# A change to a kernel

A Trainium2 kernel in raw Bass. Each change is traced through the code before it is run; then its result is given, and at the end why.

## The inputs

From the reference program:

~~~python
D_MODEL = 1024
BATCH = 1
SEQ = 512
DEPTH = 1
D_MIX = D_MODEL
MLSTM_WIDTH = D_MIX // 2
N_MLSTM_HEADS = 4
HEAD_DIM = MLSTM_WIDTH // N_MLSTM_HEADS
POOL_WIDTH = D_MIX - MLSTM_WIDTH
POOL_WINDOWS = (2, 4, 8, 16)
N_POOL_GROUPS = len(POOL_WINDOWS)
POOL_GROUP_DIM = POOL_WIDTH // N_POOL_GROUPS
CONV_WIDTH = 4
CHUNK = 64
D_FF = 2816
EPS = 1e-6
OFF_QK = 0
OFF_V = 2 * MLSTM_WIDTH
OFF_O = 3 * MLSTM_WIDTH
OFF_G = 4 * MLSTM_WIDTH
OFF_P = OFF_G + 2 * N_MLSTM_HEADS
D_IN_PROJ = OFF_P + POOL_WIDTH
kernel_name = "hymba_mlstm_pool_macaron"
_drawn_inputs = setup_inputs
def setup_inputs(seed: int = 0) -> dict:
    key = jax.random.key(seed)
    ks = jax.random.split(key, 24)
    nrm = lambda k, shape, scale: jax.random.normal(k, shape, jnp.float32) * scale
    gain = lambda k, shape: 1.0 + 0.1 * jax.random.normal(k, shape, jnp.float32)
    col_scale = jnp.ones((D_IN_PROJ,), jnp.float32).at[OFF_G:OFF_P].set(0.1)
    w_in = nrm(ks[5], (DEPTH, D_MODEL, D_IN_PROJ), D_MODEL ** -0.5) * col_scale
    b_i = nrm(ks[6], (DEPTH, N_MLSTM_HEADS), 0.1)
    b_f = jnp.linspace(3.0, 6.0, N_MLSTM_HEADS, dtype=jnp.float32)[None, :] + nrm(ks[7], (DEPTH, N_MLSTM_HEADS), 0.1)
    return {
        "x": nrm(ks[0], (BATCH, SEQ, D_MODEL), 1.0),
        "ffn1_norm": gain(ks[1], (DEPTH, D_MODEL)),
        "ffn1_w_gate": nrm(ks[2], (DEPTH, D_MODEL, D_FF), D_MODEL ** -0.5),
        "ffn1_w_up": nrm(ks[3], (DEPTH, D_MODEL, D_FF), D_MODEL ** -0.5),
        "ffn1_w_down": nrm(ks[4], (DEPTH, D_FF, D_MODEL), D_FF ** -0.5),
        "mix_norm": gain(ks[8], (DEPTH, D_MODEL)),
        "w_in": w_in,
        "b_gates": jnp.concatenate([b_i, b_f], axis=-1),
        "conv_w": nrm(ks[9], (DEPTH, CONV_WIDTH, 2 * MLSTM_WIDTH), CONV_WIDTH ** -0.5),
        "conv_b": nrm(ks[10], (DEPTH, 2 * MLSTM_WIDTH), 0.01),
        "mh_norm": gain(ks[11], (DEPTH, MLSTM_WIDTH)),
        "pool_w": nrm(ks[12], (DEPTH, N_POOL_GROUPS, POOL_GROUP_DIM, POOL_GROUP_DIM), POOL_GROUP_DIM ** -0.5),
        "pool_scale": gain(ks[13], (DEPTH, POOL_WIDTH)),
        "w_out": nrm(ks[14], (DEPTH, D_MIX, D_MODEL), D_MIX ** -0.5),
        "ffn2_norm": gain(ks[15], (DEPTH, D_MODEL)),
        "ffn2_w_gate": nrm(ks[16], (DEPTH, D_MODEL, D_FF), D_MODEL ** -0.5),
        "ffn2_w_up": nrm(ks[17], (DEPTH, D_MODEL, D_FF), D_MODEL ** -0.5),
        "ffn2_w_down": nrm(ks[18], (DEPTH, D_FF, D_MODEL), D_FF ** -0.5),
        "final_norm": gain(ks[19], (D_MODEL,)),
    }
def setup_inputs(seed=0):
    import zlib
    import numpy as np
    out = dict(_drawn_inputs(seed))
    spreads = {}
    factors = {'conv_b': 24.57}
    for name, (base, spread) in spreads.items():
        noise = np.random.default_rng([zlib.crc32(name.encode()), seed]).standard_normal(out[name].shape)
        drawn = base * np.exp(spread * noise) if base else spread * noise
        out[name] = __import__('jax').numpy.asarray(drawn.astype(out[name].dtype))
    for name, factor in factors.items():
        out[name] = (out[name] * factor).astype(out[name].dtype)
    return out
~~~

## The kernel

This version passes the check below. Parts that the changes do not touch are left out, as marked.

~~~python
from contextlib import ExitStack
import numpy as np
import concourse.bass as bass
from concourse import mybir
F32 = mybir.dt.float32
F32R = mybir.dt.float32r
I32 = mybir.dt.int32
ALU = mybir.AluOpType
ACT = mybir.ActivationFunctionType
P = 128
T = 512
D = 1024
KD = D // P
FF = 2816
FB = FF // P
HEADS = 4
TB = T // P
EPS = 1e-6
ROOT_EPS = 1e-3
K_SCALE = float(P) ** -0.5
WINDOWS = (2, 4, 8, 16)
MAXWIN = 16
TINY = 1e-37
RSQRT_SEED = float(0x5F1FFFF9)
RSQRT_A, RSQRT_B = 0.703952253, 2.38924456
UNIT = 8 * P
SLOTS = 4
RAWS = 2
DN_UNITS = 3
PLAIN = (4, 2)
NSP = (FB - PLAIN[0], FB - PLAIN[1])
SB = (0, NSP[0])
UPP1 = 0
DN1 = UPP1 + 2 * PLAIN[0]
MIX = DN1 + DN_UNITS * KD
QK_UNIT = [MIX + i for i in (1, 2, 3, 4, 6, 7, 9, 10)]
V_UNIT = [MIX + i for i in (5, 8, 11, 12)]
O_UNIT = MIX + 13
PL_UNIT = O_UNIT + HEADS
WO_UNIT = PL_UNIT + HEADS
UPP2 = WO_UNIT + KD
DN2 = UPP2 + 2 * PLAIN[1]
N_UNITS = DN2 + DN_UNITS * KD
SUP = (N_UNITS, N_UNITS + 2 * NSP[0])
AFTER = (DN1, DN2)
N_ROWS = N_UNITS + 2 * (NSP[0] + NSP[1])
PLAIN_BANKS = ((0, 1), (2, 3), (4, 5), (6, 1))
HALF = T // 2
KH = KD // 2
# ... lines 50 to 56 stand in the diff
STEPS = 10
LAST_STEPS = 4
IDLE = 4
FIRST_DVE = 5
HSTEPS = STEPS + 1
MEAN_AT = (4, 5, 4, 4, 4)
V_GAIN = 0
V_CONVW = V_GAIN + 4 * KD
V_CONVB = V_CONVW + 4 * KD
V_MH = V_CONVB + KD
V_PSC = V_MH + HEADS
V_BG = V_PSC + HEADS
V_MEAN_D = V_BG + 1
V_MEAN_H = V_MEAN_D + 1
V_INV = V_MEAN_H + 1
V_EPS = V_INV + HEADS * MAXWIN
N_VEC = V_EPS + 1
S_OFF = {0: 0, 1: 512, 3: 896, 2: 1024}
S_COLS = 1280
def build_layer(nc, weights, pool_w, x_t, vecs, consts, neg_rows, root_rows, norm_rows, out):
    ctx = ExitStack()
    with ctx:
        def sb(name, shape, dt=F32):
            return ctx.enter_context(nc.sbuf_tensor(name, shape, dt))
        def sem(name):
            return ctx.enter_context(nc.semaphore(name))
        raw = sb("raw", [P, RAWS, UNIT])
        sums = sb("sums", [P, 4, T])
        w_hi = sb("w_hi", [P, SLOTS, UNIT], F32R)
        w_lo = sb("w_lo", [P, SLOTS, UNIT], F32R)
        x = sb("x", [P, KD, T])
        xg_hi = sb("xg_hi", [P, KD, T], F32R)
        xg_lo = sb("xg_lo", [P, KD, T], F32R)
        act_hi = sb("act_hi", [P, FB, T], F32R)
        act_lo = sb("act_lo", [P, FB, T], F32R)
        QK, VB, SC, PO, PW = 0, 8, 12, 15, 17
        work = sb("work", [P, 5, T])
        rinv = sb("rinv", [P, T])
        vec = sb("vec", [P, N_VEC])
        ident = sb("ident", [P, P])
        ones = sb("ones", [P, P])
        mask = sb("mask", [P, P])
        rcol = sb("rcol", [P, TB])
        ycol = sb("ycol", [P, TB])
        tcol = sb("tcol", [P, TB])
# ... lines 102 to 108 left out
        with ExitStack() as ffn_only:
            xe_hi = ffn_only.enter_context(nc.sbuf_tensor("xe_hi", [P, 3, KH, HALF], F32R))
            xe_lo = ffn_only.enter_context(nc.sbuf_tensor("xe_lo", [P, 3, KH, HALF], F32R))
# ... lines 112 to 118 left out
        ps = ctx.enter_context(nc.psum_tensor("ps", [P, 8, T], F32))
# ... lines 120 to 122 left out
        g_half = (work[:, 0, 0:HALF], work[:, 0, HALF:T])
        u_half = (work[:, 1, 0:HALF], work[:, 1, HALF:T])
        p1_sb = (work[:, 2, 0:HALF], work[:, 2, HALF:T])
        p5_sb = (work[:, 3, 0:HALF], work[:, 3, HALF:T])
        u2_sb = (work[:, 4, 0:HALF], work[:, 4, HALF:T])
        b1_sb = sums[:, 1]
        tt = sums[:, 2:4].rearrange("p a n -> p (a n)")
        ps_a = ps[:, 7, 0:HALF]
        ps_b = (ps[:, 4, 0:HALF], ps[:, 5, 0:HALF])
        ps_c = (ps[:, 6, 0:HALF], ps[:, 0, 0:HALF])
# ... lines 133 to 135 left out
        y_half = [t[:].rearrange("p k n -> p (k n)").rearrange("p (d n) -> p d n", n=HALF) for t in (sums, raw)]
# ... lines 137 to 149 left out
        v_bank = (0, 7, 5, 6)
        def proj_bank(i):
            return (1 + i) % 2
        raw_in = [sem(f"raw_in{i}") for i in range(RAWS)]
        x_in = [sem(f"x_in{i}") for i in range(KD)]
        first_in = [sem(f"first_in{i}") for i in range(KD)]
        vec_in, const_in, pw_in, stored = sem("vec_in"), sem("const_in"), sem("pw_in"), sem("stored")
        zero_hi, first_hi, first_lo = sem("zero_hi"), sem("first_hi"), sem("first_lo")
        early_hi, early_lo, half_used = sem("early_hi"), sem("early_lo"), sem("half_used")
        hi_made, lo_made, unit_used = sem("hi_made"), sem("lo_made"), sem("unit_used")
        x_new, xhi_made, xg_made = sem("x_new"), sem("xhi_made"), sem("xg_made")
        sq_made, ssq_made, ssq_zero = sem("sq_made"), sem("ssq_made"), sem("ssq_zero")
        ms_made, rep_made, rinv_made = sem("ms_made"), sem("rep_made"), sem("rinv_made")
        col_step = sem("col_step")
        gate_scaled, silu_made = sem("gate_scaled"), sem("silu_made")
        prod_made, act_hi_made, act_made = sem("prod_made"), sem("act_hi_made"), sem("act_made")
        b1_made, t_step, t_hi_made, te_made, b11_made = sem("b1_made"), sem("t_step"), sem("t_hi_made"), sem("te_made"), sem("b11_made")
        blk_in = [sem(f"blk_in{i}") for i in range(4)]
        s_made = {i: sem(f"s{i}_made") for i in (1, 2, 3, 4)}
        f_hi = {i: sem(f"f_hi{i}") for i in PLACE}
        f_lo = {i: sem(f"f_lo{i}") for i in PLACE}
        p_done = {i: sem(f"p_done{i}") for i in PLACE}
        p1_copied, p5_copied, u2_copied = sem("p1_copied"), sem("p5_copied"), sem("u2_copied")
        c11_made, c12_made, c22_made = sem("c11_made"), sem("c12_made"), sem("c22_made")
        y_scaled = sem("y_scaled")
        u_made, conv0, conv_step, conv_done = sem("u_made"), sem("conv0"), sem("conv_step"), sem("conv_done")
        qk_silu, qk_hi_made, qk_made = sem("qk_silu"), sem("qk_hi_made"), sem("qk_made")
        g_sum = sem("g_sum")
        g_dve, g_act, cm_made, cols_made = sem("g_dve"), sem("g_act"), sem("cm_made"), sem("cols_made")
        v_hi_made, v_made = sem("v_hi_made"), sem("v_made")
        o_scaled, o_made = sem("o_scaled"), sem("o_made")
        neg_out = sem("neg_out")
        neg_made, r_diag_made, e_made = sem("neg_made"), sem("r_diag_made"), sem("e_made")
        r_in = [sem(f"r_in{i}") for i in range(2)]
        sc_made, p_made, p_hi_made, p_split = sem("sc_made"), sem("p_made"), sem("p_hi_made"), sem("p_split")
        ks_step, ks_made = sem("ks_step"), sem("ks_made")
        num_made, sqn_made, t1_made, ms_h = sem("num_made"), sem("sqn_made"), sem("t1_made"), sem("ms_h")
        hcol_step, h_turned, hm_made = sem("hcol_step"), sem("h_turned"), sem("hm_made")
        half_made, qsq_made = sem("half_made"), sem("qsq_made")
        norm_turned, norm_out, norm_in = sem("norm_turned"), sem("norm_out"), sem("norm_in")
        turn_made, root_out, root_in = sem("turn_made"), sem("root_out"), [sem(f"root_in{i}") for i in range(2)]
        mix_hi_made, mix_made = sem("mix_hi_made"), sem("mix_made")
        pu_made, win_step, pool_step, pool_done = sem("pu_made"), sem("win_step"), sem("pool_step"), sem("pool_done")
        pool_hi_made, pool_made, pm_made = sem("pool_hi_made"), sem("pool_made"), sem("pm_made")
        pw_hi_made, pw_made, pmx_hi, pmx_made = sem("pw_hi_made"), sem("pw_made"), sem("pmx_hi"), sem("pmx_made")
# ... lines 195 to 200 stand in the diff
            return vec[:, col:col + 1]
        def f32(ap):
            return ap.bitcast(F32)
        def gate_columns(unit, part):
            return unit.rearrange("p (k n) -> p k n", n=P)[:, :, part * P // 2:(part + 1) * P // 2]
        def plain_x(k, part):
            spare, own = (act_hi, xg_hi) if part == 0 else (act_lo, xg_lo)
            return spare[:, XP + k] if k < KH else own[:, k]
        def factor(i, par, p):
            h = PLACE[i] + (par if i == 4 else 0)
            s = (AFTER[p] + h // 2) % SLOTS
            at = slice((h % 2) * T, (h % 2 + 1) * T)
            return w_hi[:, s, at], w_lo[:, s, at]
        def block_of(p, j):
            return raw[:, (AFTER[p] + j // 2) % RAWS, (j % 2) * T:(j % 2 + 1) * T]
        def first_w(tensor, k):
            return tensor[:, 0:SLOTS, k * P:(k + 1) * P]
        def first_high(k):
            if k == 0:
                return zero_hi, 1
            return (first_hi, k) if k < KD - SLOTS else (hi_made, k - KD + SLOTS + 1)
        def loads_of(n):
            return n // RAWS - 1
        @block.sync
        def _(sp):
            def load(n, k):
                sp.dma_start(raw[:, k % RAWS], weights[bass.ds(n, 1)].rearrange("a p n -> p (a n)")
                             ).then_inc(raw_in[k % RAWS], 16)
            for k in range(KD):
                if k == 0:
                    sp.dma_start(x[:, k], x_t[k * P:(k + 1) * P]).then_inc(x_in[k], 16)
                sp.dma_start(first4[:, k], weights[k // 2, :, (k % 2) * T:(k % 2 + 1) * T]).then_inc(first_in[k], 16)
                if k > 0:
                    sp.dma_start(x[:, k], x_t[k * P:(k + 1) * P]).then_inc(x_in[k], 16)
            load(SLOTS, SLOTS)
            load(SLOTS + 1, SLOTS + 1)
            def load_block(p, s, j):
                n = SUP[p] + 2 * s + j // 2
                at = slice((j % 2) * T, (j % 2 + 1) * T)
                sp.dma_start(block_of(p, j), weights[bass.ds(n, 1), :, at].rearrange("a p n -> p (a n)")
                             ).then_inc(blk_in[j], 16)
            def strassen_blocks(p):
                q = AFTER[p]
                sp.wait_ge(lo_made, q - 1)
                load_block(p, 0, 0)
# ... lines 246 to 273 left out
            def spread_norm(i):
# ... lines 275 to 278 left out
                sp.dma_start(rinv[:], norm_rows[i:i + 1].partition_broadcast(P)).then_inc(norm_in, 16)
# ... lines 280 to 282 left out
                sp.dma_start(r_all[h % 2], neg_rows[h:h + 1].partition_broadcast(P)).then_inc(r_in[h % 2], 16)
            def unit(n):
                sp.wait_ge(lo_made, n - RAWS + 1)
                load(n, n)
            units(DN1 + RAWS, MIX + 6)
            spread_norm(0)
            units(MIX + 6, MIX + 15)
            sp.wait_ge(neg_made, 1)
            sp.dma_start(neg_rows, neg_m).then_inc(neg_out, 16)
            sp.wait_ge(neg_out, 16)
            spread_row(0)
            unit(MIX + 15)
            unit(MIX + 16)
            sp.wait_ge(qk_made, 2 * HEADS)
            spread_row(1)
            sp.wait_ge(e_made, 1)
            spread_row(2)
            unit(MIX + 17)
            unit(MIX + 18)
            sp.wait_ge(e_made, 2)
            spread_row(3)
            def spread_root(h):
                sp.wait_ge(turn_made, h + 1)
                sp.dma_start(root_rows[h].rearrange("(b p) -> b p", p=P), turned[0:TB]).then_inc(root_out, 16)
                sp.wait_ge(root_out, 16 * (h + 1))
                if h >= 2:
                    sp.wait_ge(hm_made, h - 1)
                sp.dma_start(root[:, h % 2], root_rows[h:h + 1].partition_broadcast(P)).then_inc(root_in[h % 2], 16)
            spread_root(0)
            unit(MIX + 19)
            spread_root(1)
            unit(MIX + 20)
            spread_root(2)
            unit(MIX + 21)
            unit(MIX + 22)
            spread_root(3)
            units(MIX + 23, DN2)
            strassen_blocks(1)
            units(DN2 + RAWS, N_UNITS)
            for a in range(2):
                for i, (d, n) in enumerate(LAST_STORES if a == 1 else STORES):
                    if a == 1:
                        sp.wait_ge(y_made, i + 1)
                    else:
                        sp.wait_ge(yb_made, min(d + n, FIRST_DVE))
# ... lines 328 to 334 stand in the diff
                pe.matmul(acc, hi, m_hi, start=first, stop=False)
                pe.matmul(acc, hi, m_lo, start=False, stop=False)
                return pe.matmul(acc, lo, m_hi, start=False, stop=last)
            def weight(n, tile):
                s = n % SLOTS
                return w_hi[:, s, tile * P:(tile + 1) * P], w_lo[:, s, tile * P:(tile + 1) * P]
            def column_block(n, seen, acc, before=None, m_hi=xg_hi, m_lo=xg_lo, plain=False, halves=False):
                if halves:
                    pe.wait_ge(early_lo, 1)
                else:
                    pe.wait_ge(lo_made, seen + 1)
                for k in range(KD):
                    if halves and k == KH:
                        pe.wait_ge(lo_made, seen + 1)
                    if before is not None:
                        before(k)
                    hi, lo = (plain_x(k, 0), plain_x(k, 1)) if plain else (m_hi[:, k], m_lo[:, k])
                    mm = three_passes(acc, *weight(n, k), hi, lo, k == 0, k == KD - 1)
                mm.then_inc(unit_used, 1)
            def first_units():
                for k in range(KD - 1):
                    pe.wait_ge(xhi_made, k + 1)
                    pe.wait_ge(*first_high(k))
                    for n in range(SLOTS):
                        pe.matmul(ps[:, n], weight(n, k)[0], plain_x(k, 0), start=k == 0, stop=False)
                    pe.wait_ge(*((first_lo, k + 1) if k < KD - SLOTS else (lo_made, k - KD + SLOTS + 1)))
                    for n in range(SLOTS):
                        pe.matmul(ps[:, n], weight(n, k)[1], plain_x(k, 0), start=False, stop=False)
                    pe.wait_ge(xg_made, k + 1)
                    for n in range(SLOTS):
                        mm = pe.matmul(ps[:, n], weight(n, k)[0], plain_x(k, 1), start=False, stop=False)
                        if k == KH - 1 and n == 0:
                            mm.then_inc(half_used, 1)
                pe.wait_ge(const_in, 16 * 3)
                for k in range(KD - 1, KD):
                    pe.wait_ge(xg_made, k + 1)
                    pe.wait_ge(lo_made, k - KD + SLOTS + 1)
                    mean_columns(0)
                    for n in range(SLOTS):
                        mm = three_passes(ps[:, n], *weight(n, k), plain_x(k, 0), plain_x(k, 1), False, True)
                        mm.then_inc(unit_used, 1)
            def spread_columns(dst, blocks):
                for tb in blocks:
                    mm = pe.matmul(dst[:, tb * P:(tb + 1) * P], ycol[:, tb:tb + 1].broadcast_to([P, P]), ident[:],
                                   start=True, stop=True)
# ... lines 380 to 386 left out
            def replicate(stage):
                pe.wait_ge(col_step, STEPS * (stage + 1))
                spread_columns(ps_rep, range(TB)).then_inc(rep_made, 1)
            def turn_norm(stage):
                pe.wait_ge(col_step, STEPS * (stage + 1))
                pe.transpose(ps[0:TB, 7, 0:P], ycol[:], ident[:]).then_inc(rep_made, 1)
            def ffn_up(base, p, stage, mean_at, rep_at):
# ... lines 394 to 412 left out
                def moving(i, k):
# ... lines 414 to 416 left out
                    at = slice(HALF, T) if i in (3, 5) else slice(0, HALF)
# ... lines 418 to 487 left out
            def last_blocks():
# ... lines 489 to 507 left out
                def spread_half(a):
                    pe.wait_ge(col_step, STEPS * 4 + LAST_STEPS * a)
                    spread_columns(ps[:, 6], range(2 * a, 2 * a + 2)).then_inc(rep_made, 1)
# ... lines 511 to 514 left out
                for a in range(2):
                    at = slice(a * HALF, (a + 1) * HALF)
                    for f in range(FB):
# ... lines 518 to 524 left out
                        mm = three_passes(ps[:, 3 + 2 * a, 0:HALF], *weight(n, f % KD), act_hi[:, f, at], act_lo[:, f, at],
# ... lines 526 to 686 left out
            for _ in range(WARMUPS):
                pe.matmul(ps_rep[:, 0:HALF], zeros[:, 0:P], zeros[:, 0:HALF], start=True, stop=True)
# ... lines 689 to 697 left out
        def _(act):
            act.dma_start(vec[:], vecs).then_inc(vec_in, 16)
            act.preload_act_table_set("silu_and_others")
            def split_hi(k, seen, loads, first=False):
# ... lines 702 to 704 left out
                if k == MIX:
                    act.activation(gate_columns(w_hi[:, k % SLOTS], 0), gate_columns(raw[:, k % RAWS], 0), ACT.Copy
                                   ).then_inc(hi_made, 1)
                else:
                    act.activation(w_hi[:, k % SLOTS], raw[:, k % RAWS], ACT.Copy).then_inc(hi_made, 1)
            def prep_x(d, stage):
# ... lines 711 to 714 left out
                if stage < 3:
                    hi = xg_hi[:, d] if stage == 1 else plain_x(d, 0)
                    act.activation(hi, x[:, d], ACT.Copy, scale=scalar_of(V_GAIN + stage * KD + d)
# ... lines 718 to 723 left out
            def terms_first(p, k):
                if k > 0:
                    act.wait_ge(t_step, 4 * (p * KH + k))
                act.activation(b1_sb, x[:, k], ACT.Copy, scale=scalar_of(V_GAIN + 2 * p * KD + k)).then_inc(b1_made, 1)
            def terms_hi(p, k):
                act.wait_ge(t_step, 4 * (p * KH + k) + 1)
                act.activation(xg_hi[:, k, HALF:T], tt[:, 0:HALF], ACT.Copy).then_inc(t_hi_made, 1)
                act.wait_ge(t_step, 4 * (p * KH + k) + 4)
                act.activation(xe_hi[:, :, k], tt[:, HALF:].rearrange("p (a n) -> p a n", n=HALF), ACT.Copy
                               ).then_inc(t_hi_made, 1)
            def own_block(p):
                act.wait_ge(xg_made, KD * 2 * p + KH)
                act.activation(xg_hi[:, 0:KH, 0:HALF], f32(act_hi[:, XP:FB, 0:HALF]), ACT.Copy).then_inc(b11_made, 1)
                act.activation(xg_lo[:, 0:KH, 0:HALF], f32(act_lo[:, XP:FB, 0:HALF]), ACT.Copy).then_inc(b11_made, 1)
            def ffn_up(base, p, stage):
                q = AFTER[p]
                def hi_of(i, s, par):
# ... lines 741 to 748 left out
                    act.activation(factor(i, par, p)[0], src, ACT.Copy).then_inc(f_hi[i], 1)
# ... lines 750 to 752 left out
                def act_high(f):
                    act.wait_ge(prod_made, f + (p * FB + 1))
                    hi = act_hi[:, bass.ds(f, 1)].rearrange("p a n -> p (a n)")
                    act.activation(hi, u_full, ACT.Copy).then_inc(act_hi_made, 1)
                def split_after(j):
# ... lines 758 to 763 left out
                    act.activation(w_hi[:, n % SLOTS], raw[:, n % RAWS], ACT.Copy).then_inc(hi_made, 1)
                def iteration(s, par, head=False, tail=False):
                    act.wait_ge(p_done[1], s + (SB[p] + 1))
                    act.activation(p1_sb[par], ps_b[par], ACT.Copy).then_inc(p1_copied, 1)
# ... lines 768 to 772 left out
                    act.activation(p5_sb[par], ps_c[par], ACT.Copy).then_inc(p5_copied, 1)
# ... lines 774 to 784 left out
                    act.activation(u2_sb[par], ps_b[par], ACT.Copy).then_inc(u2_copied, 1)
# ... lines 786 to 801 left out
                if p == 0:
# ... lines 803 to 805 left out
                    act.activation(w_hi[:, 0, 0:T], raw[:, 0, 0:T], ACT.Copy).then_inc(early_hi, 1)
# ... lines 807 to 812 left out
                    act.activation(w_hi[:, 0, T:], raw[:, 0, T:], ACT.Copy).then_inc(hi_made, 1)
# ... lines 814 to 845 left out
                    silu(PLAIN[p] - 1)
                    hi_of(7, 0, 0)
                    hi_of(4, 0, 0)
                    act_high(PLAIN[p] - 1)
                iteration(0, 0, head=True)
                iteration(1, 1)
                with act.Fori(1, NSP[p] // 2 - 1) as it:
                    iteration(it * 2, 0)
                    iteration(it * 2 + 1, 1)
                iteration(NSP[p] - 2, 0)
                iteration(NSP[p] - 1, 1, tail=True)
                silu(FB - 1)
                split_after(2)
                act_high(FB - 1)
                split_after(3)
            def out_blocks(base, per, stage):
                for d in range(KD):
                    for i in range(per):
                        n = base + per * d + SLOTS + i
                        if n < N_UNITS:
                            split_hi(n, n, loads_of(n))
                    if stage == 3 and d == KD - 1:
                        last_gains()
                        continue
                    prep_x(d, stage)
                    square_x(d, stage)
                    if stage == 2 and d >= KH:
                        if d == KH:
                            own_block(1)
                        else:
                            terms_hi(1, d - KH - 1)
                        terms_first(1, d - KH)
                    if stage == 3:
                        act.wait_ge(sq_made, KD * stage + d - FIRST_SQ + 1)
                        act.activation(x[:, d], x[:, d], ACT.Copy, scale=scalar_of(V_GAIN + 3 * KD + d)
                                       ).then_inc(gained, 1)
            def last_gains():
                for a in range(2):
                    at = slice(a * HALF, (a + 1) * HALF)
                    act.wait_ge(last_sq, a + 1)
                    if a == 1:
                        act.wait_ge(ms_made, 5)
                        act.activation(acol[:, 2:4], ps_rep[:, 2:4], ACT.Sqrt, bias=vec[:, V_EPS:V_EPS + 1]
                                       ).then_inc(root_made, 1)
                    act.activation(x[:, KD - 1, at], x[:, KD - 1, at], ACT.Copy,
                                   scale=scalar_of(V_GAIN + 4 * KD - 1)).then_inc(gained, 1)
                    if a == 0:
                        act.preload_act_table_set("sqrt_and_others")
            def turn_norm_out(i):
                act.wait_ge(rep_made, i + 2)
                if i >= 1:
                    act.wait_ge(root_out, 16 * HEADS)
                act.activation((turned, mask)[i][0:TB], ps[0:TB, 7, 0:P], ACT.Copy).then_inc(norm_turned, 1)
            def mixer():
                nxt = [MIX + SLOTS]
                def split_next():
                    split_hi(nxt[0], nxt[0], loads_of(nxt[0]))
                    nxt[0] += 1
                split_next()
                act.preload_act_table_set("natural_log_exp_and_others")
                turn_norm_out(0)
                fr = slice(32, 32 + HEADS)
                act.wait_ge(g_dve, 1)
                act.activation(arena[fr, 1], arena[fr, 0], ACT.Abs, bias=vec[fr, V_BG:V_BG + 1]).then_inc(g_act, 1)
                act.wait_ge(g_act, 1)
                act.activation(arena[fr, 1], arena[fr, 1], ACT.Exp, scale=-1.0).then_inc(g_act, 1)
                act.wait_ge(g_act, 2)
                act.activation(arena[fr, 1], arena[fr, 1], ACT.Ln, bias=ones[fr, 0:1]).then_inc(g_act, 1)
                def finish_qk(i):
                    h, is_k = i // 2, i % 2
                    act.wait_ge(conv_done, i + 1)
                    act.activation(work[:, 2 + i % 2], work[:, 2 + i % 2], ACT.Silu).then_inc(qk_silu, 1)
                    act.wait_ge(qk_silu, i + 1)
                    act.activation(act_hi[:, QK + h + HEADS * is_k], work[:, 2 + i % 2], ACT.Copy,
                                   scale=K_SCALE if is_k else 1.0).then_inc(qk_hi_made, 1)
                pending = None
                for n in range(MIX + 1, V_UNIT[2]):
                    if n in QK_UNIT:
                        i = QK_UNIT.index(n)
                        act.wait_ge(u_made, i + 1)
                        if i >= 2:
                            act.wait_ge(qk_made, i - 1)
                        b = i // 2 + HEADS * (i % 2)
                        act.activation(work[:, 2 + i % 2], work[:, i % 2], ACT.Identity,
                                       bias=scalar_of(V_CONVB + b), scale=scalar_of(V_CONVW + 4 * b + 3)
                                       ).then_inc(conv0, 1)
                    else:
                        finish_qk(pending)
                        pending = None
                    split_next()
                    if pending is not None:
                        finish_qk(pending)
                    pending = i if n in QK_UNIT else None
                finish_qk(pending)
                act.preload_act_table_set("exp_and_others")
# ... lines 941 to 961 left out
                def probs_hi(h):
# ... lines 963 to 965 left out
                    act.activation(p_hi, probs, ACT.Copy).then_inc(p_hi_made, 1)
# ... lines 967 to 977 left out
                def turn_out(h):
# ... lines 979 to 983 left out
                    act.activation(turned[0:TB], ps[0:TB, 7, 0:P], ACT.Copy).then_inc(turn_made, 1)
                def mixed_hi(h):
                    act.wait_ge(hm_made, h + 1)
                    act.wait_ge(half_made, 1)
                    act.activation(act_hi[:, QK + h], t1[h % 2], ACT.Copy, scale=half_mh[:, h:h + 1]
                                   ).then_inc(mix_hi_made, 1)
                def pool_hi(i):
# ... lines 991 to 993 left out
                    act.activation(act_hi[:, PO + i % 2], pool_sums[i % 2][(HEADS - i) % 2], ACT.Copy).then_inc(pool_hi_made, 1)
                def pool_mixed_hi(i):
                    g = HEADS - 1 - i
                    act.wait_ge(pm_made, i + 1)
                    act.activation(act_hi[:, QK + HEADS + g], ps[:, 2 + i % 2], ACT.Copy,
                                   scale=scalar_of(V_PSC + g)).then_inc(pmx_hi, 1)
                weights_of(0)
                for tb in range(TB):
                    act.wait_ge(unit_used, V_UNIT[3] + 1)
                    act.activation(act_hi[:, VB + tb], ps[:, v_bank[tb]], ACT.Copy, scale=rcol[:, tb:tb + 1]
# ... lines 1004 to 1009 left out
                act.activation(act_hi[:, PW], arena[:, 4], ACT.Copy).then_inc(pw_hi_made, 1)
# ... lines 1011 to 1045 left out
            for k in range(KD):
                if k == 0:
                    act.wait_ge(vec_in, 16)
                else:
                    act.wait_ge(first_in[k], 16)
                    act.activation(first_w(w_hi, k), first4[:, k].rearrange("p (a n) -> p a n", n=P), ACT.Copy
# ... lines 1052 to 1064 left out
        def _(pool):
# ... lines 1066 to 1068 left out
            pool.wait_ge(const_in, 16 * 3)
            pool.wait_ge(unit_used, DN1 + 1)
            pool.dma_start(arena[:, 4], pool_w).then_inc(pw_in, 16)
            def masked_rows(h):
                pool.wait_ge(r_in[h % 2], 16 * (h // 2 + 1))
                if h == 0:
                    pool.wait_ge(cols_made, 1)
                else:
                    pool.wait_ge(e_made, h)
                for S in range(TB):
                    at = slice(S * P, (S + 1) * P)
                    ins = pool.tensor_tensor(r_diag[:, at], r_all[h % 2][:, at], mask[:], ALU.add)
                ins.then_inc(r_diag_made, 1)
            def key_sums(h):
                pool.wait_ge(p_made, h + 1)
                if h >= 1:
                    pool.wait_ge(num_made, h)
                pool.tensor_copy(key_sum[:, 0:P], probs[:, 0:P])
                pool.tensor_tensor(key_sum[:, P:T], probs[:, P:T], probs[:, S_OFF[1]:S_OFF[1] + 3 * P],
                                   ALU.add).then_inc(ks_step, 1)
                for S in (2, 3):
                    pool.wait_ge(ks_step, (TB - 2) * h + S - 1)
                    add = pool.tensor_tensor(key_sum[:, S * P:T], key_sum[:, S * P:T],
                                             probs[:, S_OFF[S]:S_OFF[S] + T - S * P], ALU.add)
                    add.then_inc(ks_step if S == 2 else ks_made, 1)
            masked_rows(0)
            for h in range(HEADS):
                if h + 1 < HEADS:
                    masked_rows(h + 1)
                key_sums(h)
            win = 0
            for i in range(HEADS):
                g = HEADS - 1 - i
                pool.wait_ge(pu_made, i + 1)
                src = pool_u[i % 2]
                for s in range(g + 1):
                    dst = pool_sums[i % 2][s % 2]
                    sh = 1 << s
                    if s > 0:
                        pool.wait_ge(win_step, win)
                    pool.tensor_copy(dst[:, 0:sh], src[:, 0:sh])
                    pool.tensor_tensor(dst[:, sh:T], src[:, sh:T], src[:, 0:T - sh], ALU.add).then_inc(win_step, 1)
                    win += 1
                    src = dst
            pool.wait_ge(last_rinv, 1)
# ... lines 1114 to 1119 stand in the diff
                dve.wait_ge(hi_made, seen + 1)
                if k == MIX:
                    dve.tensor_tensor(gate_columns(w_hi[:, k % SLOTS], 1), gate_columns(raw[:, k % RAWS], 0),
                                      f32(gate_columns(w_hi[:, k % SLOTS], 0)), ALU.subtract).then_inc(lo_made, 1)
                else:
                    dve.tensor_tensor(w_lo[:, k % SLOTS], raw[:, k % RAWS], f32(w_hi[:, k % SLOTS]),
                                      ALU.subtract).then_inc(lo_made, 1)
            def split_xg(d, stage):
                dve.wait_ge(xhi_made, KD * stage + d + 1)
                hi, lo = (xg_hi[:, d], xg_lo[:, d]) if stage == 1 else (plain_x(d, 0), plain_x(d, 1))
                dve.scalar_tensor_tensor(lo, x[:, d], scalar_of(V_GAIN + stage * KD + d),
                                         f32(hi), ALU.mult, ALU.subtract).then_inc(xg_made, 1)
            def add_square(d, stage):
                n = KD * stage + d
                dve.wait_ge(sq_made, n - FIRST_SQ + 1)
                if d == 0:
                    dve.wait_ge(ssq_zero, stage)
                else:
                    dve.wait_ge(ssq_made, n)
                dve.tensor_tensor(ssq, ssq, sq[n % 2], ALU.add).then_inc(ssq_made, 1)
            def clear_squares(stage):
                dve.wait_ge(ms_made, stage)
                dve.memset(ssq, 0.0).then_inc(ssq_zero, 1)
            def rsqrt(step, count, c=slice(0, TB)):
                def then(ins):
                    nonlocal count
                    ins.then_inc(step, 1)
                    count += 1
                    dve.wait_ge(step, count)
                then(dve.tensor_scalar(ycol[:, c].bitcast(I32), acol[:, c].bitcast(I32), -0.5, RSQRT_SEED, ALU.mult, ALU.add))
                then(dve.scalar_tensor_tensor(tcol[:, c], ycol[:, c], -RSQRT_A, acol[:, c], ALU.mult, ALU.mult))
                then(dve.tensor_tensor(tcol[:, c], tcol[:, c], ycol[:, c], ALU.mult))
                then(dve.scalar_tensor_tensor(ycol[:, c], tcol[:, c], RSQRT_A * RSQRT_B, ycol[:, c], ALU.add, ALU.mult))
                then(dve.tensor_tensor(tcol[:, c], acol[:, c], ycol[:, c], ALU.mult))
                then(dve.tensor_tensor(tcol[:, c], tcol[:, c], ycol[:, c], ALU.mult))
                then(dve.tensor_scalar(bcol[:, c], tcol[:, c], 0.375, -1.25, ALU.mult, ALU.add))
                then(dve.tensor_tensor(bcol[:, c], bcol[:, c], tcol[:, c], ALU.mult))
                then(dve.scalar_tensor_tensor(ycol[:, c], bcol[:, c], 1.875, ycol[:, c], ALU.add, ALU.mult))
                return count
            def inverse_rms(stage, c=slice(0, TB)):
                base = STEPS * stage
                dve.wait_ge(ms_made, stage + 1)
                dve.tensor_scalar(acol[:, c], ps_rep[:, c], EPS, None, ALU.add).then_inc(col_step, 1)
                dve.wait_ge(col_step, base + 1)
                done = rsqrt(col_step, base + 1, c)
# ... lines 1165 to 1169 left out
            def take_rinv(stage):
                dve.wait_ge(rep_made, stage + 1)
                dve.tensor_copy(rinv[:], ps_rep).then_inc(rinv_made, 1)
                dve.wait_ge(rinv_made, 1 + stage // 2)
            def terms(p, k):
                at = 4 * (p * KH + k)
                far = scalar_of(V_GAIN + 2 * p * KD + KH + k)
                b11, b12 = b1_sb[:, 0:HALF], b1_sb[:, HALF:T]
                x21, x22 = x[:, KH + k, 0:HALF], x[:, KH + k, HALF:T]
                t1, t3, t2, t4 = (tt[:, i * HALF:(i + 1) * HALF] for i in range(4))
# ... lines 1180 to 1188 left out
            def terms_lo(p, k):
                dve.wait_ge(t_hi_made, 2 * (p * KH + k) + 1)
                dve.tensor_tensor(xg_lo[:, k, HALF:T], tt[:, 0:HALF], f32(xg_hi[:, k, HALF:T]),
# ... lines 1192 to 1194 left out
                dve.tensor_tensor(xe_lo[:, :, k], tt[:, HALF:].rearrange("p (a n) -> p a n", n=HALF),
                                  f32(xe_hi[:, :, k]), ALU.subtract).then_inc(te_made, 1)
            def ffn_up(base, p, stage):
# ... lines 1198 to 1229 left out
                def plain_gate(f):
# ... lines 1231 to 1233 left out
                    dve.tensor_tensor(g_full, ps[:, PLAIN_BANKS[f][0]], rinv[:], ALU.mult).then_inc(gate_scaled, 1)
# ... lines 1235 to 1240 left out
                def gate(s, par):
# ... lines 1242 to 1246 left out
                    dve.tensor_tensor(g_full, g_full, rinv[:], ALU.mult).then_inc(gate_scaled, 1)
# ... lines 1248 to 1368 left out
            def out_blocks(base, per, stage, acc_of, scaled):
                for d in range(KD if stage < 3 else KD - 1):
# ... lines 1371 to 1375 left out
                    if scaled:
                        dve.tensor_tensor(work[:, d % 2], acc_of(d), rinv[:], ALU.mult).then_inc(y_scaled, 1)
# ... lines 1378 to 1396 left out
            def mixer():
# ... lines 1398 to 1406 left out
                def gates_in():
# ... lines 1408 to 1413 left out
                    dve.tensor_tensor(arena[0:36, 0], arena[0:36, 1], rinv[0:36, :], ALU.mult).then_inc(g_dve, 1)
# ... lines 1415 to 1445 left out
                def scaled(i):
                    dve.wait_ge(unit_used, QK_UNIT[i] + 1)
                    dve.tensor_tensor(work[:, i % 2], ps[:, qk_bank[i % 3]], rinv[:], ALU.mult).then_inc(u_made, 1)
# ... lines 1449 to 1481 left out
                def gate(h):
                    dve.wait_ge(unit_used, O_UNIT + h + 1)
                    dve.tensor_tensor(gate_of[h % 2], ps[:, proj_bank(h)], rinv[:], ALU.mult).then_inc(o_scaled, 1)
# ... lines 1485 to 1523 left out
                def pool_in(i):
                    dve.wait_ge(unit_used, PL_UNIT + i + 1)
                    dve.tensor_tensor(pool_u[i % 2], ps[:, proj_bank(HEADS + i)], rinv[:], ALU.mult).then_inc(pu_made, 1)
                def pool_mean(i):
                    g = HEADS - 1 - i
                    u, s, dst = pool_u[i % 2], pool_sums[i % 2][g % 2], pool_sums[i % 2][(g + 1) % 2]
                    dve.wait_ge(win_step, sum(HEADS - k for k in range(i + 1)))
# ... lines 1531 to 1598 left out
                pool_lo(2)
                pool_mixed_lo(1)
                pool_lo(3)
                split_next()
                pool_mixed_lo(2)
                pool_mixed_lo(3)
                clear_squares(2)
                assert nxt[0] == WO_UNIT + SLOTS
            def last_rms(c):
                count = STEPS * 4
                def then(ins):
                    nonlocal count
                    ins.then_inc(col_step, 1)
                    count += 1
                    dve.wait_ge(col_step, count)
                dve.wait_ge(root_made, 1)
                then(dve.reciprocal(ycol[:, c], acol[:, c]))
                then(dve.scalar_tensor_tensor(tcol[:, c], ps_rep[:, c], EPS, ycol[:, c], ALU.add, ALU.mult))
                then(dve.scalar_tensor_tensor(bcol[:, c], tcol[:, c], -0.5, ycol[:, c], ALU.mult, ALU.mult))
                then(dve.scalar_tensor_tensor(ycol[:, c], bcol[:, c], 1.5, ycol[:, c], ALU.add, ALU.mult))
                assert count == STEPS * 4 + LAST_STEPS
            def last_block():
                d = KD - 1
                for a in range(2):
                    at = slice(a * HALF, (a + 1) * HALF)
                    dve.wait_ge(last_made, a + 1)
                    dve.tensor_tensor(work[:, 0, at], ps[:, 3 + 2 * a, 0:HALF], rinv[:, at], ALU.mult).then_inc(y_scaled, 1)
                    dve.wait_ge(y_scaled, 2 * KD + a)
                    dve.scalar_tensor_tensor(x[:, d, at], work[:, 0, at], 0.5, x[:, d, at],
                                             ALU.mult, ALU.add).then_inc(last_x, 1)
                    dve.wait_ge(last_x, a + 1)
                    if a == 0:
                        dve.wait_ge(ssq_made, 4 * KD - 2)
                    dve.tensor_tensor(sq[1][:, at], x[:, d, at], x[:, d, at], ALU.mult).then_inc(last_sq, 1)
                    if a == 0:
                        inverse_rms(3, slice(0, 2))
                    else:
                        last_rms(slice(2, 4))
                    dve.wait_ge(rep_made, 4 + a)
                    if a == 0:
                        dve.tensor_copy(rinv[:, at], ps[:, 6, at]).then_inc(last_rinv, 1)
                        for k in range(FIRST_DVE):
                            dve.wait_ge(gained, k + 1)
                            dve.tensor_tensor(y_half[a][:, k], x[:, k, at], ps[:, 6, at], ALU.mult).then_inc(yb_made, 1)
                for d, n in LAST_STORES:
# ... lines 1644 to 1649 stand in the diff
            for k in range(KD):
                dve.wait_ge(*first_high(k))
                dve.tensor_tensor(first_w(w_lo, k), first4[:, k].rearrange("p (a n) -> p a n", n=P), f32(first_w(w_hi, k)),
                                  ALU.subtract).then_inc(first_lo if k < KD - SLOTS else lo_made, 1)
                if k == 0:
                    dve.wait_ge(vec_in, 16)
                split_xg(k, 0)
                if k >= 2:
                    add_square(k - 1, 0)
            add_square(KD - 1, 0)
            ffn_up(UPP1, 0, 0)
            out_blocks(DN1, DN_UNITS, 1, lambda d: ps[:, 2 + d % 2], True)
            mixer()
            out_blocks(WO_UNIT, 1, 2, lambda d: ps[:, 4 + d % 4], False)
            ffn_up(UPP2, 1, 2)
            out_blocks(DN2, DN_UNITS, 3, lambda d: ps[:, 2 + d % 2], True)
            last_block()
def _blocks(w):
    rows, cols = w.shape
    return w.reshape(rows // P, P, cols // P, P).transpose(2, 1, 0, 3).reshape(cols // P, P, rows)
def _blocks_by_k(units):
    n = len(units)
    by_k = units.reshape(n, P, KD, P).transpose(2, 1, 0, 3)
    return by_k.reshape(KD // 2, 2, P, n * P).transpose(0, 2, 1, 3).reshape(KD // 2, P, 2 * n * P)
def kernel(**inputs):
    import concourse.bacc as bacc
    from concourse.bass_utils import run_bass_kernel_spmd
    a = {k: np.asarray(v) for k, v in inputs.items()}
    def ffn(p, plain):
        gate, up = _blocks(a[p + "_w_gate"][0]), _blocks(a[p + "_w_up"][0])
        both = np.stack([gate, up], 1).reshape(2 * FB, P, UNIT)
        down = np.zeros((KD, P, DN_UNITS, UNIT), np.float32)
        down.reshape(KD, P, DN_UNITS * UNIT)[:, :, :FF] = _blocks(a[p + "_w_down"][0])
        down = down.transpose(0, 2, 1, 3).reshape(DN_UNITS * KD, P, UNIT)
        return both[:2 * plain], down, both[2 * plain:]
    def mixer():
        w = a["w_in"][0]
        half = D // 2
        gates = np.zeros((D, P), np.float32)
        gates[:, 0:HEADS] = w[:, 4 * half:4 * half + HEADS]
        gates[:, 32:32 + HEADS] = w[:, 4 * half + HEADS:4 * half + 2 * HEADS]
        yield _blocks(gates)
        q, k = _blocks(w[:, 0:half]), _blocks(w[:, half:2 * half])
        qk = np.stack([q, k], 1).reshape(2 * HEADS, P, UNIT)
        v = w[:, 2 * half:3 * half].reshape(4, 2, P, half).transpose(0, 2, 1, 3).reshape(4, P, UNIT)
# ... lines 1695 to 1719 left out
        at = V_INV + MAXWIN * g
# ... lines 1721 to 1727 left out
    out = nc.dram_tensor("out", (2, P, KD, HALF), F32, kind="ExternalOutput").ap()
# ... lines 1729 to 1734 left out
~~~

## The check

Each version is built for the chip and then run in the instruction-level simulator with its race detector on. The run must end, and the outputs must be finite and agree with the reference within bounds. A version can fail by a data race, a semaphore race, a deadlock, NaN or inf, wrong values, a read of memory that it has not written, or a refusal by the build. The simulator fills memory that was never written with NaN and refuses most reads of bytes that still belong to an earlier tile. The race detector takes semaphore waits and drains, with what follows from them, as order. Queue order serves between TensorE's matmuls and transposes, except in the row-tile case below; on another engine it does not order a compute instruction's write after an earlier compute instruction's read, whatever the distance. It also counts as data races, when nothing orders them, two engines on one PSUM bank and 32-partition quadrant, reads included; two matmuls from different row tiles of one tiling mode into one bank and quadrant; and two Pool instructions in which different Q7 cores both read or both write the same 16 partitions, the cores being counted from each operand's start partition. A wait on an engine's compute instruction covers its earlier compute instructions. Most reads of SBUF or PSUM bytes last written under another tensor's name are refused, padding included.

## Change 1, to the kernel above

~~~diff
--- before.py
+++ after.py
@@ -50,7 +50,8 @@
 PLACE = {1: 0, 5: 1, 6: 2, 2: 3, 7: 4, 4: 5, 3: 7}
 T_OF = {7: 0, 6: 1, 4: 2}
 STORES = ((0, 2), (2, 2), (4, 2), (6, 1), (7, 1))
-LAST_STORES = ((0, 1), (1, 1), (2, 2), (4, 2), (6, 2))
+LAST_STORES = ((0, 1), (1, 1), (2, 2), (6, 2))
+POOL_STORE = (4, 2)
 FIRST_SQ = 1
 WARMUPS = 4
 SUMW = 64
@@ -195,6 +196,7 @@
         zeros_made, y_made = sem("zeros_made"), sem("y_made")
         last_made, last_x, last_sq = sem("last_made"), sem("last_x"), sem("last_sq")
         gained, last_rinv, ya_made = sem("gained"), sem("last_rinv"), sem("ya_made")
+        half_rinv = sem("half_rinv")
         yb_made, root_made = sem("yb_made"), sem("root_made")
         block = ctx.enter_context(nc.Block())
         def scalar_of(col):
@@ -328,7 +330,10 @@
                         if d + n > FIRST_DVE:
                             sp.wait_ge(ya_made, d + n - FIRST_DVE)
                     sp.dma_start(out[a, :, d:d + n], y_half[a][:, d:d + n]).then_inc(stored, 16)
-            sp.wait_ge(stored, 16 * (len(STORES) + len(LAST_STORES)))
+            d, n = POOL_STORE
+            sp.wait_ge(ya_made, KD - FIRST_DVE + n)
+            sp.dma_start(out[1, :, d:d + n], y_half[1][:, d:d + n]).then_inc(stored, 16)
+            sp.wait_ge(stored, 16 * (len(STORES) + len(LAST_STORES) + 1))
         @block.tensor
         def _(pe):
             def three_passes(acc, hi, lo, m_hi, m_lo, first, last):
@@ -1114,6 +1119,10 @@
             for d in range(FIRST_DVE, KD):
                 pool.wait_ge(gained, d + 1)
                 pool.tensor_tensor(y_half[0][:, d], x[:, d, 0:HALF], rinv[:, 0:HALF], ALU.mult).then_inc(ya_made, 1)
+            pool.wait_ge(half_rinv, 1)
+            for d in range(POOL_STORE[0], sum(POOL_STORE)):
+                pool.wait_ge(gained, d + 1)
+                pool.tensor_tensor(y_half[1][:, d], x[:, d, HALF:T], rinv[:, HALF:T], ALU.mult).then_inc(ya_made, 1)
         @block.vector
         def _(dve):
             def split_lo(k, seen):
@@ -1644,6 +1653,8 @@
                     dve.wait_ge(gained, d + n if d + n < KD else KD + 1)
                     dve.tensor_tensor(y_half[1][:, d:d + n], x[:, d:d + n, at],
                                       ps[:, 6:7, at].broadcast_to([P, n, HALF]), ALU.mult).then_inc(y_made, 1)
+                    if d == 0:
+                        dve.tensor_copy(rinv[:, at], ps[:, 6, at]).then_inc(half_rinv, 1)
             dve.memset(zeros[:, 0:HALF], 0.0).then_inc(zeros_made, 1)
             dve.wait_ge(first_in[0], 16)
             dve.tensor_copy(first_w(w_hi, 0), first4[:, 0].rearrange("p (a n) -> p a n", n=P)).then_inc(zero_hi, 1)
~~~

### Trace

1. Hunks in order.
   - Constants: `LAST_STORES` loses `(4, 2)`; `POOL_STORE = (4, 2)` is new.
   - Semaphores: `half_rinv` is added.
   - SP: one more store of `y_half[1][:, 4:6]` behind `ya_made`, and the last `stored` count gains 1.
   - Pool: waits on `half_rinv`, then two products from `x` and `rinv[:, HALF:T]` into `y_half[1]` (the tensor `raw`), each incrementing `ya_made`.
   - DVE: after the d == 0 product, a copy of `ps[:, 6, at]` into `rinv[:, at]` that increments `half_rinv`.

2. Is every output block of half 1 still made and stored once? The DVE loop makes 0, then 1, then 2-3, then 6-7. Pool runs `range(POOL_STORE[0], sum(POOL_STORE))` = range(4, 6), so 4 and 5. SP stores [0], [1], [2:4] and [6:8], then `out[1, :, 4:6]`. The union is 0..7 with no repeat. Block d lies in `raw` at elements d*256 to d*256+255; blocks 4 and 5 are elements 1024-1535, the first half of slot 1, inside the 2048 elements per partition.

3. DVE waits in the shortened loop. `dve.wait_ge(gained, d + n if d + n < KD else KD + 1)` gives 1, 2, 4, 9. ACT increments `gained` for d = 0..6 in `out_blocks` (7), then twice in `last_gains` (8, 9). The last product reads x[6] and x[7] in the second half and needs 9, which it has. `y_made` reaches 4, and SP waits 1, 2, 3, 4, matching the four entries.

4. `ya_made` arithmetic. The older Pool loop covers d = 5, 6, 7 and brings it to 3. SP waits for half 0: store (4, 2) has d+n = 6, so 1; (6, 1) waits 2; (7, 1) waits 3. Pool then adds 2, reaching 5. The new wait is `KD - FIRST_DVE + n` = 8 - 5 + 2 = 5. Could an early wait be met by the wrong increment? All increments come from one engine in the order of its blocks: 1 is block 5, 2 is block 6, 3 is block 7, and the new ones follow. No second producer competes.

5. `stored`: 5 + 4 + 1 = 10 stores, 160 in total. Only the full total is waited for, so the finishing order of these DMAs does not matter.

6. The new write of `rinv[:, HALF:T]`. After `for a in range(2)` finishes, `at` is slice(256, 512), so the copy takes columns 256-511 of bank 6 into columns 256-511 of `rinv`. Shapes are [128, 256] on both sides, fp32, PSUM to SBUF, legal on VectorE. The condition `d == 0` holds once, on the first entry, so `half_rinv` reaches exactly 1.

7. Can that write overtake an earlier reader? The nearest is in `last_block` with a = 1: `dve.tensor_tensor(work[:, 0, at], ps[:, 3 + 2 * a, 0:HALF], rinv[:, at], ALU.mult).then_inc(y_scaled, 1)`. Queue order alone would not order this write after that read. The following `dve.wait_ge(y_scaled, 2 * KD + a)` waits for 17. Increments are 8 from stage 1, 7 from stage 3, then 1 for each half: a = 1 brings the total to 17. Thus the wait includes this very read and the earlier DVE ones. Pool's older products read only `rinv[:, 0:HALF]`, columns 0-255, so they cannot meet it. The DMA from `spread_norm` belongs to earlier stages, and DVE has since consumed its row.

8. Is bank 6 complete and quiet at the copy? `spread_half(1)` writes columns 256-511 and increments `rep_made`; DVE passed `rep_made` >= 5 before the loop. The d == 0 product already reads that bank, and the d = 1 product reads it afterwards, both on DVE. The copy sits between two reads of the same engine, so it adds no partner from another engine. TensorE's last printed user of bank 6 is that same spread.

9. Pool's reads. `rinv[:, HALF:T]` comes after `pool.wait_ge(half_rinv, 1)`, attached to the copy itself, so the values have landed. `x[:, 4, HALF:T]` and `x[:, 5, HALF:T]` come after `gained` 5 and 6; ACT's gain covers all of `x[:, d]`. Pool already waited for 8 for block 7. Nothing later writes x[4] or x[5]: `last_gains` and `last_block` touch only d = 7. Could Pool take x before its residual update? The gain follows the square wait, and that increment follows the update, so no.

10. Pool's write into `raw`. Earlier users include the weight loads, ACT's `w_hi` copies and DVE's `w_lo` subtractions. DVE waits for `hi_made` before each subtraction in `split_lo`, and ACT's copy follows its load. Waiting on `half_rinv` covers all earlier DVE instructions, thus these accesses too. Formerly DVE wrote blocks 4-5 knowing `gained` >= 6; Pool now knows 8 and DVE's state after the first product, so no ordering knowledge is lost. DVE's other products write blocks 0-3 and 6-7, disjoint from 4-5. The storing DMAs read disjoint blocks as well. The name remains `raw`, so no foreign-name read arises.

11. Pool against Pool: every operand starts at partition 0 and spans 128, so core k always has partitions 16k to 16k+15. The products write different blocks, and neither reads the other's output. All three operands are in SBUF, which meets the Trainium skill's rule in "PSUM — Partial Sum Buffer" that GpSimd cannot touch PSUM; the copy into `rinv` serves exactly that.

12. Circular waits? Pool needs `last_rinv`, `gained` 8 and `half_rinv`. DVE reaches the copy needing `rep_made` 5 and `gained` 1. ACT's path to `gained` 9 needs `last_sq` 2 and `ms_made` 5. None of these waits on the new Pool products or SP's new store. SP takes its Pool wait after the `y_made` waits, whose DVE producer does not wait for SP. The chain is acyclic.

13. Semaphore space: the printed declarations total about 150 to 160, including one more now, under the 256 on the core, of which some are reserved. No memory buffer grows. The values are unchanged: the same fp32 product, with the multiplier copied unrounded into SBUF.

14. Weighing: the riskiest new access is the overwrite of `rinv[:, HALF:T]`, closed by `dve.wait_ge(y_scaled, 2 * KD + a)`; Pool's read is closed by `pool.wait_ge(half_rinv, 1)`. The left-out definitions do not give a specific fault. The forecast is that the version should pass.

Verdict before the run: it passes the check (chance of passing: 95 in 100).

### Result

The version passed the check. It also gave the right result on a Trainium2 chip.

## Why change 1 passed

A near version failed with a data race:

~~~text
PsumBankConflict: PSUM bank conflict (core 0): DVE READ(ps) and the earlier Activation READ(ps) both use PSUM bank 6, partitions 0-31, and nothing orders them: the earlier instruction is Activation instruction #750 and engine DVE is only synchronized with Activation instructions through #748.
Prior Instruction I-4649 : ACT Activation wait:S[rep_made]>=5 out=[dt.float32@rinv_set+256:[[512, 128], [1, 256]]] in=[dt.float32@ps_set+3328:[[4096, 128], [1, 256]], 0, 1, 0] func=ActivationFunctionType.Copy  update:S[half_rinv]++1
[cut]
~~~

From that version to this one:

~~~diff
--- before.py
+++ after.py
@@ -897,6 +897,4 @@
                     if a == 0:
                         act.preload_act_table_set("sqrt_and_others")
-                act.wait_ge(rep_made, 5)
-                act.activation(rinv[:, HALF:T], ps[:, 6, HALF:T], ACT.Copy).then_inc(half_rinv, 1)
             def turn_norm_out(i):
                 act.wait_ge(rep_made, i + 2)
@@ -1656,4 +1654,6 @@
                     dve.tensor_tensor(y_half[1][:, d:d + n], x[:, d:d + n, at],
                                       ps[:, 6:7, at].broadcast_to([P, n, HALF]), ALU.mult).then_inc(y_made, 1)
+                    if d == 0:
+                        dve.tensor_copy(rinv[:, at], ps[:, 6, at]).then_inc(half_rinv, 1)
             dve.memset(zeros[:, 0:HALF], 0.0).then_inc(zeros_made, 1)
             dve.wait_ge(first_in[0], 16)
~~~

The easiest place to break was the second reader of PSUM bank 6. Pool needs the scale in SBUF, so something must copy `ps[:, 6, at]` into `rinv[:, at]` while DVE's `y_half[1]` products read the same bank.

Here DVE itself makes that copy, between its products, so no second engine reads the bank. TensorE's write is ordered before it by `dve.wait_ge(rep_made, 4 + a)`, which is 5 for the second half. Pool reads only the SBUF copy, after `pool.wait_ge(half_rinv, 1)`.

In the near version ACT made the copy after `act.wait_ge(rep_made, 5)`. DVE also proceeds on `rep_made` 5 and never waits for the ACT copy. The message names ACT's copy, #750 (`update:S[half_rinv]`), against a DVE read of bank 6, with DVE synchronized only through #748; #748 is likely the `ACT.Sqrt` that increments `root_made`. Both accesses are reads, yet they conflict.

The deciding rule is that two engines may not use one bank and quadrant unordered, reads included. It comes from the message and from the PSUM page, which measured ScalarE-read with VectorE-read colliding on trn2.

The overwrite of `rinv[:, HALF:T]` is ordered after DVE's reads by `dve.wait_ge(y_scaled, 2 * KD + a)`: 8 + 7 + 2 = 17.

The trace in hindsight. The forecast was right. Step 8 decided it: the copy "adds no partner from another engine", which is exactly what the near version lacked. Step 7 closed the `rinv` overwrite with a count of 17, which recounts correctly, as do 5 for `ya_made`, 160 for `stored`, 9 for `gained` and 155 printed semaphores. 

Step 7's remark that DVE had consumed the `spread_norm` row and step 9's "that increment follows the update" rest partly on left-out lines. The pass settles both for the simulator's race check. The weighing ranked the `rinv` overwrite as riskiest, while the near run shows bank 6 to be the place that really broke.

To carry over. When a value in PSUM is copied out for another engine while one engine still reads its bank, check which engine makes the copy: a second reader needs a semaphore order in that bank and quadrant, although both only read.
